# A change to a kernel

A Trainium2 kernel in raw Bass. Each change is traced through the code before it is run; then its result is given, and at the end why.

## The inputs

From the reference program:

~~~python
D_MODEL = 1024
BATCH = 1
SEQ = 1024
DEPTH = 1
DEC_BATCH = 8
DEC_SEQ = 1
PAST_LEN = 8192
PAGE_SIZE = 128
MIX_WIDTH = D_MODEL
SSM_WIDTH = MIX_WIDTH // 2
CONV_WIDTH = MIX_WIDTH - SSM_WIDTH
SSM_GROUP = 16
N_SSM_GROUPS = SSM_WIDTH // SSM_GROUP
SSM_STATE = 64
CONV_K = 3
CONV_HEADS = 8
D_FF = 2816
IN_PROJ_WIDTH = SSM_WIDTH + 3 * CONV_WIDTH
EPS = 1e-6
DT_MIN = 1e-3
DT_MAX = 1e-1
kernel_name = "hymba_s5_shortconv_macaron_step"
~~~

The reference program's inputs, by name, type and shape:

~~~text
x_prompt: float32 [1, 1024, 1024]
x_sample: float32 [8, 1, 1024]
state_ssm_re: float32 [1, 8, 32, 64]
state_ssm_im: float32 [1, 8, 32, 64]
state_conv: float32 [1, 8, 2, 512]
ffn1_norm: float32 [1, 1024]
ffn1_w_gate: float32 [1, 1024, 2816]
ffn1_w_up: float32 [1, 1024, 2816]
ffn1_w_down: float32 [1, 2816, 1024]
mix_norm: float32 [1, 1024]
w_in: float32 [1, 1024, 2048]
ssm_lambda_re: float32 [1, 32, 64]
ssm_lambda_im: float32 [1, 32, 64]
ssm_log_dt: float32 [1, 32]
ssm_b_re: float32 [1, 32, 64, 16]
ssm_b_im: float32 [1, 32, 64, 16]
ssm_c_re: float32 [1, 32, 16, 64]
ssm_c_im: float32 [1, 32, 16, 64]
ssm_d: float32 [1, 512]
ssm_w_glu: float32 [1, 512, 512]
ssm_b_glu: float32 [1, 512]
conv_w: float32 [1, 3, 512]
w_out: float32 [1, 1024, 1024]
ffn2_norm: float32 [1, 1024]
ffn2_w_gate: float32 [1, 1024, 2816]
ffn2_w_up: float32 [1, 1024, 2816]
ffn2_w_down: float32 [1, 2816, 1024]
final_norm: float32 [1024]
~~~

## The kernel

This version passes the check below. Parts that the changes do not touch are left out, as marked.

~~~python
from contextlib import ExitStack
import numpy as np
import concourse.bass as bass
from concourse import mybir
F32 = mybir.dt.float32
F32R = mybir.dt.float32r
ALU = mybir.AluOpType
ACT = mybir.ActivationFunctionType
P = 128
D = 1024
DC = D // P
SEQ = 1024
DEC = 8
S8 = 8
NK = SEQ // S8
NT = SEQ + DEC
TB = 3
TW = NT // TB
QW = TW // 4
XN = TB * DC
FF = 2816
NF = FF // P
W = 512
WC = W // P
# ... lines 25 to 31 left out
YC = DEC + NK
# ... lines 33 to 37 left out
class Unit:
    def __init__(self, slot, before):
        self.slot, self.before = slot, before
    def full(self, bank):
        return 3 * self.before + bank + 1
    def at(self, step):
# ... lines 44 to 62 stand in the diff
    add("buffer", 1)
# ... lines 64 to 71 left out
    for j in range(4):
        add(("y", j), j % 2)
    add("states", 0)
# ... lines 75 to 87 stand in the diff
WEIGHTED += [("glu", j) for j in range(WC)]
# ... lines 89 to 94 stand in the diff
def hybrid_trunk(nc, a, o):
    ctx = ExitStack()
    def sb(name, shape, dt=F32, stack=ctx):
        return stack.enter_context(nc.sbuf_tensor(name, shape, dt))
    def sem(name):
        return ctx.enter_context(nc.semaphore(name))
    def dram(name, shape):
        return nc.dram_tensor(name, shape, F32, kind="Internal").ap()
    with ctx:
        HT = sb("HT", [P, DC, NT])
        RAW = sb("RAW", [P, 3, D])
        WH = sb("WH", [P, 3, D], F32R)
        WL = sb("WL", [P, 3, D], F32R)
        IDENT = sb("IDENT", [P, P])
        ONES = sb("ONES", [P, P])
        S = sb("S", [P, NT])
        T = sb("T", [P, NT])
        GAIN = sb("GAIN", [P, 3, DC])
        EPSC = sb("EPSC", [P, 1])
# ... lines 114 to 119 left out
        RQ = sb("RQ", [QW, 2 * TB, 4])
# ... lines 121 to 131 left out
        HH = sb("HH", [P, 2, NT], F32R)
        HL = sb("HL", [P, 2, NT], F32R)
# ... lines 134 to 139 left out
        R = sb("R", [P, NT])
# ... lines 141 to 157 left out
        XH = sb("XH", [P, DC, NT], F32R)
        XL = sb("XL", [P, DC, NT], F32R)
# ... lines 160 to 186 left out
        AB = [[ctx.enter_context(nc.psum_tensor(f"bank{s}{b}", [P, 512], F32)) for b in range(3)] for s in range(2)]
        DB = [ctx.enter_context(nc.psum_tensor(f"bank_down{b}", [P, 512], F32)) for b in range(2)]
        UD = dram("u_scratch", [W, NT])
# ... lines 190 to 192 left out
        banks_full = [sem("banks_full_0"), sem("banks_full_1")]
        banks_free = [sem("banks_free_0"), sem("banks_free_1")]
        raw_full = [sem(f"raw_full_{s}") for s in range(3)]
        w_hi = [sem(f"w_hi_{s}") for s in range(3)]
        w_split = [sem(f"w_split_{s}") for s in range(3)]
# ... lines 198 to 202 left out
        x_in = [sem(f"x_in_{s}") for s in range(S8 + 1)]
# ... lines 204 to 207 left out
        diag_x = sem("diag_x")
        xt_full = sem("xt_full")
        xt_free = sem("xt_free")
# ... lines 211 to 217 stand in the diff
        sums_done = sem("sums_done")
        rt_done = sem("rt_done")
# ... lines 220 to 225 stand in the diff
        b_in = sem("b_in")
# ... lines 227 to 259 left out
        def cols(tb):
# ... lines 261 to 267 stand in the diff
        x_rows = a["x_prompt"].rearrange("b (k s) d -> (b k) s d", s=S8)
        xs_rows = a["x_sample"].rearrange("b t d -> (b t) d")
        w_in = a["w_in"][0]
        def columns(w, n, k=DC):
            return w.rearrange("(c p) m -> p c m", p=P)[:, 0:k, n * P:(n + 1) * P] if isinstance(n, int) \
                else w.rearrange("(c p) m -> p c m", p=P)[:, 0:k, bass.ds(n * P, P)]
        def weights_of(name):
            what, j = name
            if what == "glu":
                return columns(a["ssm_w_glu"][0], j, WC)
            first = {"u": 0, "xc": W, "gb": 2 * W, "gc": 3 * W}[what] // P
            return columns(w_in, first + j)
        def down_rows(w, f):
            return w[f * P:(f + 1) * P, :] if isinstance(f, int) else w[bass.ds(f * P, P), :]
        @block.sync
        def _(sp):
# ... lines 284 to 296 stand in the diff
            for s in range(2, S8):
                sp.dma_start(X[:, s, :], x_rows[:, s, :]).then_inc(x_in[s], 16)
            sp.dma_start(XD[:, :], xs_rows).then_inc(x_in[S8], 16)
            load(1, 0, columns(a["ffn1_w_up"][0], 0))
# ... lines 301 to 314 stand in the diff
            def store_u(j):
                unit = UNITS[("u", j)]
                sp.wait_ge(banks_free[unit.slot], unit.full(2))
# ... lines 318 to 336 left out
            ug = UD.rearrange("(g c) n -> c g n", c=C16)
# ... lines 338 to 368 left out
            sp.wait_ge(banks_full[unit.slot], unit.full(2))
# ... lines 370 to 378 left out
            sp.dma_start(o["conv_prompt"][0, 0], VO[DEC:DEC + 2, :]).then_inc(small_out, 16)
# ... lines 380 to 388 stand in the diff
            sp.dma_start(GF[:, :], a["final_norm"].rearrange("(o d) -> o d", o=1).to_broadcast([P, D])).then_inc(gf_in, 16)
            y_rows = o["y_prompt"].rearrange("b (k s) d -> (b k) s d", s=S8)
            for s in range(S8 + 1):
# ... lines 392 to 399 left out
        def _(pe):
            def product3(out, wh, wl, xh, xl, first, last):
                pe.matmul(out, wh, xh, start=first, stop=False)
                pe.matmul(out, wh, xl, start=False, stop=False)
                return pe.matmul(out, wl, xh, start=False, stop=last)
            def bank_wait(unit, b):
                if isinstance(unit.before, int) and unit.before == 0:
# ... lines 407 to 412 stand in the diff
                else:
# ... lines 414 to 429 stand in the diff
                    if x_wait is not None:
                        pe.wait_ge(*x_wait[tb])
                    bank_wait(unit, tb)
                    if down is not None:
                        pe.wait_ge(h_ready, 3 * down[0] + tb + 1)
# ... lines 435 to 486 stand in the diff
                    step(i * 2 + 1, 0)
                    step(i * 2 + 2, 1)
                step(NF - 1, 0)
            pe.wait_ge(const_done, 3)
            def x_transpose(s):
                pe.wait_ge(x_in[s], 16)
                for h in range(2):
                    if s > 0:
                        pe.wait_ge(xt_free, 2 * s + h - 1)
                    for c in range(4 * h, 4 * h + 4):
# ... lines 497 to 499 left out
                        else:
# ... lines 501 to 512 stand in the diff
                for s in spreads:
                    x_spread(s)
            def parameters():
                pe.wait_ge(par_set, 3)
                pe.wait_ge(xt_free, 2 * (S8 + 1))
# ... lines 518 to 527 left out
            x_next((3,), (2,))
# ... lines 529 to 537 stand in the diff
                bank_wait(unit, b)
# ... lines 539 to 541 left out
                last.then_inc(banks_full[unit.slot], 1)
            for n in range(8, 12):
                unit, b = UNITS[("tab", n // 3)], n % 3
                bank_wait(unit, b)
# ... lines 546 to 604 left out
            last.then_inc(banks_full[unit.slot], 3)
# ... lines 606 to 610 left out
            for j in range(WC):
                project(UNITS[("glu", j)], WEIGHTS[("glu", j)], ZH, ZL, WC, x_wait=zw if j == 0 else None)
                if j >= 1:
# ... lines 614 to 620 stand in the diff
            for tb in range(TB):
                down_block(d, d % 2, tb)
            for s in range(S8 + 1):
                unit = UNITS[("out", s)]
                bank_wait(unit, 2)
                last_col = (s + 1) * NK if s < S8 else NT
                pe.wait_ge(down_free, TILES * d + DC * -(-last_col // TW))
# ... lines 628 to 631 left out
                last.then_inc(banks_full[unit.slot], 3)
        @block.scalar
        def _(act):
# ... lines 635 to 641 stand in the diff
            def h_hi(d, par, tb, wait):
# ... lines 643 to 645 left out
                act.activation(HH[:, par, cols(tb)], T[:, cols(tb)], ACT.Copy).then_inc(hi_done, 1)
            def upper(k, i):
# ... lines 648 to 654 stand in the diff
                        act.wait_ge(down_free, TILES * d + DC * tb + c + 1)
                        if i >= 3:
                            block, q = divmod(i - 3, DC)
                            act.wait_ge(acc_done, (DC - 1) * (TB * (k - 1) + block) + max(q, 1))
                        act.activation(SQ[:, (i % 3) * TW:(i % 3 + 1) * TW], HT[:, c, cols(tb)], ACT.Square
                                       ).then_inc(sq_done, 1)
# ... lines 661 to 672 stand in the diff
                squares(0, 0, DC)
                squares(1, 0, 5)
# ... lines 675 to 704 stand in the diff
                        h_hi(f + down, par, tb, (banks_free[1], uu.at(f).full(tb)))
                def step(f, par):
                    split_hi(1, f + wu, unit=uu.at(f - 1))
                    if isinstance(f, int) and f == 1:
# ... lines 709 to 719 stand in the diff
# ... lines 720 to 730 left out
# ... lines 731 to 741 stand in the diff
# ... lines 742 to 744 left out
                act.activation(JUNK[0:m, :], src, ACT.Square, accum_out=SS[0:m, s, 0:1]).then_inc(sq_x, 1)
                act.wait_ge(sq_x, s + 1)
# ... lines 747 to 756 stand in the diff
            split_hi(0, 0)
            for s in range(2, 5):
                x_rms(s)
                x_spread(s - 1)
            for i in range(DC):
                upper(0, i)
            x_rms(5)
# ... lines 764 to 770 left out
            for s in range(6, S8 + 1):
                x_spread(s)
# ... lines 773 to 804 stand in the diff
                act.wait_ge(banks_full[unit.slot], unit.full(b))
                take(act, unit, b)
                if n < 8:
                    act.activation(WT[:, 2 * n:2 * n + 2, :, :].rearrange("p g r n -> p (g r n)"), AB[unit.slot][b][:, :],
                                   ACT.Copy).then_inc(banks_free[unit.slot], 1)
                else:
                    if n == 8:
                        act.wait_ge(disc_p, 5)
                    src = AB[unit.slot][b][0:32, :].rearrange("p (g n) -> p g n", n=P)
# ... lines 814 to 828 left out
            for c in range(WC):
# ... lines 830 to 842 left out
                if c == 0:
                    for n, items in enumerate(V_BANKS):
# ... lines 845 to 847 left out
                        src = AB[vu.slot][b][:, 0:len(items) * YC].rearrange("p (q n) -> p q n", n=YC)
# ... lines 849 to 887 left out
            for j in range(WC):
                unit = UNITS[("glu", j)]
                for tb in range(TB):
                    act.wait_ge(banks_full[unit.slot], unit.full(tb))
# ... lines 892 to 894 left out
                    act.activation(S[:, cols(tb)], AB[unit.slot][tb][:, 0:TW], ACT.Sigmoid, bias=BG[:, j:j + 1]
                                   ).then_inc(banks_free[unit.slot], 1)
                for tb in range(TB):
# ... lines 898 to 911 stand in the diff
                m = NK if s < S8 else DEC
                act.wait_ge(banks_full[unit.slot], unit.full(2))
# ... lines 914 to 922 left out
        def _(dve):
            def f(t):
                return t.bitcast(F32)
            def split_lo(slot, n, k=DC):
                dve.wait_ge(w_hi[slot], n + 1)
                dve.tensor_tensor(WL[:, slot, 0:k * P], RAW[:, slot, 0:k * P], f(WH[:, slot, 0:k * P]), ALU.subtract
                                  ).then_inc(w_split[slot], 1)
            def h_lo(d, par, tb):
                dve.wait_ge(hi_done, 3 * d + tb + 1)
                dve.tensor_tensor(HL[:, par, cols(tb)], T[:, cols(tb)], f(HH[:, par, cols(tb)]), ALU.subtract
                                  ).then_inc(h_ready, 1)
# ... lines 934 to 941 left out
            def add_block(d, tb, scale=0.5):
                for j in range(DC):
                    add_tile(d, tb, j, scale)
# ... lines 945 to 954 stand in the diff
                    dve.reciprocal(RQ[:, n, :], RQ[:, n, :]).then_inc(rcp_done, 1)
                    dve.wait_ge(rcp_done, n + 1)
                    for q in range(4):
                        at = tb * TW + q * QW
                        dve.tensor_scalar(R[0:QW, at:at + QW], IDENT[0:QW, 0:QW], RQ[:, n, q:q + 1], None, ALU.mult
                                          ).then_inc(diag_done, 1)
                for tb in range(TB):
                    for j in range(DC):
                        add_tile(d, tb, j, scale)
                        if tb > 0 and j == 5:
# ... lines 965 to 978 stand in the diff
                    dve.wait_ge(banks_full[1], uu.at(n).full(tb))
                    dve.wait_ge(banks_free[0], ug.at(n).full(tb))
# ... lines 981 to 987 stand in the diff
                    split_lo(1, n + wu)
                    split_lo(2, n + (down - 1))
                    for tb in range(TB):
                        add_block(n + (down - 1), tb)
                        mul(n, tb)
                        if tb == 0:
# ... lines 994 to 1001 stand in the diff
# ... lines 1002 to 1012 left out
                split_lo(1, n + wu)
                split_lo(2, n + down - 1)
# ... lines 1015 to 1025 stand in the diff
                    last = dve.tensor_copy(LRI[:, n, :], DB[0][:, 32 * n:32 * n + GP])
# ... lines 1027 to 1029 left out
                for ri in range(2):
                    dve.wait_ge(par_full, 2 + ri)
                    for g2 in range(2):
                        half = slice(g2 * NS, (g2 + 1) * NS)
                        src = DB[1 - ri][half, :].rearrange("p (g e c) -> p g e c", e=2, c=C16)[:, :, g2, :]
                        dve.tensor_scalar(CA[half, :, ri, 0:C16], src, (1.0, -1.0)[ri], None, ALU.mult).then_inc(c_done, 1)
# ... lines 1036 to 1038 left out
            def x_tile(s):
# ... lines 1040 to 1047 left out
                dve.tensor_scalar(R[0:m, s * P:s * P + m], IDENT[0:m, 0:m], RS[0:m, s:s + 1], None, ALU.mult
                                  ).then_inc(diag_x, 1)
# ... lines 1050 to 1060 stand in the diff
            for s in range(2, 5):
                x_tile(s)
            x_scaled(0, 2)
            x_tile(5)
            x_tile(6)
            x_scaled(1, 5)
            x_tile(7)
# ... lines 1068 to 1078 stand in the diff
                    split_lo(2, DOWNC)
            unit = UNITS[("tab", 3)]
            dve.wait_ge(banks_free[unit.slot], unit.full(2))
# ... lines 1082 to 1152 left out
            for j in range(WC):
                unit = UNITS[("glu", j)]
                for tb in range(TB):
                    dve.wait_ge(banks_free[unit.slot], unit.full(tb))
                    dve.wait_ge(h_ready, 3 * (DOWNS + j - 1) + tb + 1)
# ... lines 1158 to 1161 left out
                if j < 2:
                    next_lo(("glu", j + 2))
# ... lines 1164 to 1176 stand in the diff
            for s in range(S8 + 1):
# ... lines 1178 to 1181 left out
                dve.tensor_tensor(SS[0:m, s, 0:1], SS[0:m, s, 0:1], SS[0:m, s, 1:2], ALU.add).then_inc(ss_sum, 1)
# ... lines 1183 to 1194 left out
        def _(pool):
# ... lines 1196 to 1203 left out
            pool.memset(ONES[:, :], 1.0).then_inc(const_done, 1)
            pool.memset(EPSC[:, :], EPS).then_inc(const_done, 1)
# ... lines 1206 to 1212 left out
                           ).then_inc(par_in, 16)
# ... lines 1214 to 1224 stand in the diff
                        i, n = DC * tb + c, TB * (k - 1) + tb
                        pool.wait_ge(sq_done, XN * (k - 1) + i + 1)
                        square = lambda j: SQ[:, (j % 3) * TW:(j % 3 + 1) * TW]
                        if c == 1:
                            ins = pool.tensor_tensor(R[:, cols(tb)], square(i - 1), square(i), ALU.add)
                        else:
                            pool.wait_ge(acc_done, (DC - 1) * n + c - 1)
                            ins = pool.tensor_tensor(R[:, cols(tb)], R[:, cols(tb)], square(i), ALU.add)
                        ins.then_inc(acc_done, 1)
                lower(k, 0, XN)
# ... lines 1235 to 1238 left out
            for ri, name in enumerate(("ssm_c_re", "ssm_c_im")):
                src = a[name][0].rearrange("(q g) c p -> (g c) q p", q=4)
# ... lines 1241 to 1415 left out
    for name, shape in _OUTS:
# ... lines 1417 to 1420 left out
~~~

## The check

Each version is built for the chip and then run in the instruction-level simulator with its race detector on. The run must end, and the outputs must be finite and agree with the reference within bounds. A version can fail by a data race, a semaphore race, a deadlock, NaN or inf, wrong values, a read of memory that it has not written, or a refusal by the build. The simulator fills memory that was never written with NaN and refuses most reads of bytes that still belong to an earlier tile. The race detector takes semaphore waits and drains, with what follows from them, as order. Queue order serves between TensorE's matmuls and transposes, except in the row-tile case below; on another engine it does not order a compute instruction's write after an earlier compute instruction's read, whatever the distance. It also counts as data races, when nothing orders them, two engines on one PSUM bank and 32-partition quadrant, reads included; two matmuls from different row tiles of one tiling mode into one bank and quadrant; and two Pool instructions in which different Q7 cores both read or both write the same 16 partitions, the cores being counted from each operand's start partition. A wait on an engine's compute instruction covers its earlier compute instructions. Most reads of SBUF or PSUM bytes last written under another tensor's name are refused, padding included.

## Change 1, to the kernel above

~~~diff
--- before.py
+++ after.py
@@ -44,19 +44,22 @@
         return Unit(self.slot, self.before + step)
 def plan():
     units, used, weights, loaded = {}, [0, 0], {}, [0, 0, 0]
-    def add(name, slot, weighted=False, times=1):
+    def weigh(name, slot, times=1):
+        weights[name] = (slot, loaded[slot])
+        loaded[slot] += times
+    def add(name, slot, weighted=False, times=1, weights_in=None):
         units[name] = Unit(slot, used[slot])
         used[slot] += times
         if weighted:
-            weights[name] = loaded[slot]
-            loaded[slot] += times
-    for n in range(3):
-        add(("rms", n), 1)
+            weigh(name, slot if weights_in is None else weights_in, times)
     add("gate1", 0, True, NF)
     add("up1", 1, True, NF)
-    add("norm2", 1)
-    for j in range(WC):
-        add(("u", j), j % 2, True)
+    weigh("down1", 2, NF - 1)
+    weigh("last1", 0)
+    for j, slot in enumerate((2, 1, 0, 1)):
+        add(("u", j), j % 2, True, weights_in=slot)
+    weigh("downc", 2, WC)
+    weigh("downs", 2, WC - 1)
     for n in range(4):
         add(("tab", n), n % 2)
     add("carried", 0)
@@ -75,13 +78,21 @@
     add("vout", 1)
     for j in range(WC):
         add(("glu", j), j % 2, True)
-    add("norm3", 1)
+    weigh("last_s", 1)
+    weigh("up2_first", 2)
+    weigh("down2", 2, NF - 1)
     add("gate2", 0, True, NF)
-    add("up2", 1, True, NF)
+    add("up2", 1)
+    weigh("up2_rest", 1, NF - 1)
+    used[1] += NF - 1
+    weigh("last2", 0)
     for s in range(S8 + 1):
         add(("out", s), s % 2)
     return units, weights
 UNITS, WEIGHTS = plan()
+FIRST_UP = {"1": WEIGHTS["up1"], "2": WEIGHTS["up2_first"]}
+UP = {"1": WEIGHTS["up1"][1], "2": WEIGHTS["up2_rest"][1] - 1}
+GATE = {"1": WEIGHTS["gate1"][1], "2": WEIGHTS["gate2"][1]}
 WEIGHTED = [("u", j) for j in range(WC)]
 for _c in range(WC):
     WEIGHTED += [("xc", _c), ("gc", _c), ("gb", _c)]
@@ -89,6 +100,9 @@
 DOWN1, DOWNC, DOWNS, DOWN2 = 0, NF, NF + WC, NF + 2 * WC
 ND = 2 * NF + 2 * WC
 TILES = TB * DC
+def down_weights(d):
+    special = {NF - 1: "last1", DOWNS + WC - 1: "last_s", ND - 1: "last2"}
+    return WEIGHTS[special[d]] if isinstance(d, int) and d in special else (2, d)
 V_ITEMS = 2 * GP
 V_BANKS = [list(range(b, min(b + 3, V_ITEMS))) for b in range(0, V_ITEMS, 3)]
 Y_BANKS = [[0, 1, 2], [3, 4, 5], [6, 7]]
@@ -211,7 +225,7 @@
         par_full = sem("par_full")
         par_free = sem("par_free")
         xn_hi = sem("xn_hi")
-        xn_ready = sem("xn_ready")
+        xn_low = [sem("xn_low_pool"), sem("xn_low_dve")]
         xn_tmp = sem("xn_tmp")
         sq_done = sem("sq_done")
         acc_done = sem("acc_done")
@@ -220,6 +234,8 @@
         rcp_done = sem("rcp_done")
         diag_done = sem("diag_done")
         const_done = sem("const_done")
+        spread_full = sem("spread_full")
+        spread_free = sem("spread_free")
         gain_in = sem("gain_in")
         consts_in = sem("consts_in")
         c_in = sem("c_in")
@@ -261,7 +277,18 @@
             return slice(tb * TW, (tb + 1) * TW)
         def ring(i):
             return (S, T)[i % 6 // 3][:, (i % 3) * TW:(i % 3 + 1) * TW]
+        def by_dve(i):
+            return i % 3 == 2
+        def low_count(k, i):
+            if by_dve(i):
+                return xn_low[1], XN // 3 * k + (i + 1) // 3
+            return xn_low[0], XN // 3 * 2 * k + (i + 1) - (i + 1) // 3
+        def wait_xn(eng, k):
+            eng.wait_ge(*low_count(k, XN - 2))
+            eng.wait_ge(*low_count(k, XN - 1))
         def take(eng, unit, bank=0):
+            if isinstance(unit.before, int) and 3 * unit.before + bank == 0:
+                return
             eng.wait_ge(banks_free[unit.slot], 3 * unit.before + bank)
         def last_tile(d):
             return TILES * (d + 1)
@@ -284,13 +311,12 @@
             def load(slot, n, src):
                 if not (isinstance(n, int) and n == 0):
                     sp.wait_ge(w_split[slot], n)
-                k = src.shape[1] if slot < 2 else DC
-                dst = RAW[:, slot, 0:k * P]
-                if slot < 2:
-                    dst = dst.rearrange("p (c m) -> p c m", m=P)
+                dst = RAW[:, slot, :]
+                if len(src.shape) == 3:
+                    dst = dst.rearrange("p (c m) -> p c m", m=P)[:, 0:src.shape[1]]
                 sp.dma_start(dst, src).then_inc(raw_full[slot], 16)
             def load_named(name):
-                load(UNITS[name].slot, WEIGHTS[name], weights_of(name))
+                load(*WEIGHTS[name], weights_of(name))
             for s in range(2):
                 sp.dma_start(X[:, s, :], x_rows[:, s, :]).then_inc(x_in[s], 16)
             load(0, 0, columns(a["ffn1_w_gate"][0], 0))
@@ -301,14 +327,18 @@
             sp.dma_start(o["conv_sample"][0, :, 0, :], a["state_conv"][0, :, 1, :]).then_inc(small_out, 16)
             load(2, 0, down_rows(a["ffn1_w_down"][0], 0))
             def ffn_rest(which, wg, wu, wd, down):
-                with sp.Fori(1, NF) as f:
-                    load(0, f + WEIGHTS["gate" + which], columns(wg, f))
-                    load(1, f + WEIGHTS["up" + which], columns(wu, f))
+                with sp.Fori(1, NF - 1) as f:
+                    load(0, f + GATE[which], columns(wg, f))
+                    load(1, f + UP[which], columns(wu, f))
                     load(2, f + down, down_rows(wd, f))
+                f = NF - 1
+                load(0, f + GATE[which], columns(wg, f))
+                load(1, f + UP[which], columns(wu, f))
+                load(*WEIGHTS["last" + which], down_rows(wd, f))
             ffn_rest("1", a["ffn1_w_gate"][0], a["ffn1_w_up"][0], a["ffn1_w_down"][0], DOWN1)
             for j in range(2):
                 load_named(("u", j))
-            sp.wait_ge(xn_ready, 2 * XN)
+            wait_xn(sp, 1)
             for ri, name in enumerate(("state_ssm_re", "state_ssm_im")):
                 sp.dma_start(CARR[:, ri, :], a[name][0].rearrange("b (g e) p -> (b g) (e p)", e=2)).then_inc(carr_in, 16)
             sp.dma_start(CBUF[:, :], a["state_conv"][0].rearrange("b r c -> (b r) c")).then_inc(carr_in, 16)
@@ -380,9 +410,9 @@
             for j in range(2, WC):
                 load_named(("glu", j))
                 load(2, DOWNS + j - 1, down_rows(a["w_out"][0], j - 1))
-            load(0, WEIGHTS["gate2"], columns(a["ffn2_w_gate"][0], 0))
-            load(2, DOWNS + 3, down_rows(a["w_out"][0], 3))
-            load(1, WEIGHTS["up2"], columns(a["ffn2_w_up"][0], 0))
+            load(*WEIGHTS["gate2"], columns(a["ffn2_w_gate"][0], 0))
+            load(*WEIGHTS["last_s"], down_rows(a["w_out"][0], 3))
+            load(*WEIGHTS["up2_first"], columns(a["ffn2_w_up"][0], 0))
             load(2, DOWN2, down_rows(a["ffn2_w_down"][0], 0))
             ffn_rest("2", a["ffn2_w_gate"][0], a["ffn2_w_up"][0], a["ffn2_w_down"][0], DOWN2)
             sp.wait_ge(small_out, 16 * 7)
@@ -407,6 +437,7 @@
                     return
                 pe.wait_ge(banks_free[unit.slot], 3 * unit.before + b - 2)
             def down_tile(d, par, tb, j):
+                slot = down_weights(d)[0]
                 tile = TILES * d + DC * tb + j
                 if isinstance(d, int) and d == 0 and tb == 0 and j < 2:
                     pe.wait_ge(par_free, 3)
@@ -414,16 +445,18 @@
                     pe.wait_ge(down_free, tile - 1)
                 out = DB[(DC * tb + j) % 2][:, 0:TW]
                 m = slice(j * P, (j + 1) * P)
-                product3(out, WH[:, 2, m], WL[:, 2, m], HH[:, par, cols(tb)], HL[:, par, cols(tb)], True, True
+                product3(out, WH[:, slot, m], WL[:, slot, m], HH[:, par, cols(tb)], HL[:, par, cols(tb)], True, True
                          ).then_inc(down_full, 1)
             def down_start(d):
-                pe.wait_ge(w_split[2], d + 1)
+                slot, n = down_weights(d)
+                pe.wait_ge(w_split[slot], n + 1)
             def down_block(d, par, tb):
                 pe.wait_ge(h_ready, 3 * d + tb + 1)
                 for j in range(DC):
                     down_tile(d, par, tb, j)
-            def project(unit, weight, xh=XH, xl=XL, k=DC, x_wait=None, xn=None, down=None, after={}):
-                pe.wait_ge(w_split[unit.slot], weight + 1)
+            def project(unit, weight, xh=XH, xl=XL, k=DC, x_wait=None, down=None):
+                slot, number = weight
+                pe.wait_ge(w_split[slot], number + 1)
                 if down is not None:
                     down_start(down[0])
                 for tb in range(TB):
@@ -435,52 +468,65 @@
                     out = AB[unit.slot][tb][:, 0:TW]
                     for c in range(k):
                         m = slice(c * P, (c + 1) * P)
-                        if xn is not None:
-                            pe.wait_ge(xn_ready, XN * xn + DC * tb + c + 1)
-                        last = product3(out, WH[:, unit.slot, m], WL[:, unit.slot, m], xh[:, c, cols(tb)],
+                        last = product3(out, WH[:, slot, m], WL[:, slot, m], xh[:, c, cols(tb)],
                                         xl[:, c, cols(tb)], c == 0, c == k - 1)
                         if c == k - 1:
                             last.then_inc(banks_full[unit.slot], 1)
                         if down is not None:
                             down_tile(down[0], down[1], tb, c)
-                        if (tb, c) in after:
-                            after[tb, c]()
-            def norm_sums(unit, k, tb):
-                bank_wait(unit, tb)
+            def project_two(units, weights, k, after):
+                for slot, number in weights:
+                    pe.wait_ge(w_split[slot], number + 1)
+                for tb in range(TB):
+                    for unit in units:
+                        bank_wait(unit, tb)
+                    for group in (((0, 1),) if tb < TB - 1 else ((0,), (1,))):
+                        for c in range(DC):
+                            m = slice(c * P, (c + 1) * P)
+                            if group[0] == 0:
+                                pe.wait_ge(*low_count(k, DC * tb + c))
+                            for n in group:
+                                slot = weights[n][0]
+                                last = product3(AB[units[n].slot][tb][:, 0:TW], WH[:, slot, m], WL[:, slot, m],
+                                                XH[:, c, cols(tb)], XL[:, c, cols(tb)], c == 0, c == DC - 1)
+                                if c == DC - 1:
+                                    last.then_inc(banks_full[units[n].slot], 1)
+                            if (tb, c) in after:
+                                after[tb, c]()
+            def norm_sums(free, k, tb):
+                pe.wait_ge(banks_free[free.slot], free.full(tb))
                 pe.wait_ge(acc_done, (DC - 1) * (TB * (k - 1) + tb + 1))
                 for q in range(4):
                     at = tb * TW + q * QW
-                    last = pe.matmul(AB[unit.slot][tb][0:QW, TW + q:TW + q + 1], R[:, at:at + QW], ONES[:, 0:1],
+                    last = pe.matmul(AB[1][tb][0:QW, TW + q:TW + q + 1], R[:, at:at + QW], ONES[:, 0:1],
                                      start=True, stop=True)
                 last.then_inc(sums_done, 1)
-            def norm_spread(unit, k, tb):
+            def norm_spread(k, tb):
                 for q in range(4):
                     at = tb * TW + q * QW
                     pe.wait_ge(diag_done, 4 * (TB * (k - 1) + tb) + q + 1)
-                    last = pe.matmul(AB[unit.slot][tb][:, q * QW:(q + 1) * QW], ONES[0:QW, :], R[0:QW, at:at + QW],
+                    last = pe.matmul(AB[1][tb][:, q * QW:(q + 1) * QW], ONES[0:QW, :], R[0:QW, at:at + QW],
                                      start=True, stop=True)
-                last.then_inc(banks_full[unit.slot], 1)
-            def last_down(d, unit, k):
+                last.then_inc(spread_full, 1)
+            def last_down(d, free, k):
                 down_start(d)
                 for tb in range(TB):
                     pe.wait_ge(h_ready, 3 * d + tb + 1)
                     for j in range(DC):
                         down_tile(d, d % 2, tb, j)
                         if tb > 0 and j == 4:
-                            norm_sums(unit, k, tb - 1)
+                            norm_sums(free, k, tb - 1)
                         if tb > 0 and j == DC - 1:
-                            norm_spread(unit, k, tb - 1)
-                return {(0, 3): lambda: norm_sums(unit, k, TB - 1), (1, 0): lambda: norm_spread(unit, k, TB - 1)}
-            def ffn(which, down, xn, after, between):
+                            norm_spread(k, tb - 1)
+                return {(0, 3): lambda: norm_sums(free, k, TB - 1), (1, 0): lambda: norm_spread(k, TB - 1)}
+            def ffn(which, down, k, after, between):
                 ug, uu = UNITS["gate" + which], UNITS["up" + which]
-                wg, wu = WEIGHTS["gate" + which], WEIGHTS["up" + which]
-                project(ug, wg, xn=xn, after=after)
-                project(uu, wu)
+                project_two((ug, uu), (WEIGHTS["gate" + which], FIRST_UP[which]), k, after)
                 if between is not None:
                     between()
                 def step(f, par):
-                    project(ug.at(f), f + wg)
-                    project(uu.at(f), f + wu, down=(f + (down - 1), par))
+                    project(ug.at(f), (0, f + GATE[which]))
+                    project(uu.at(f), (1, f + UP[which]), down=(f + (down - 1), par))
                 step(1, 0)
                 step(2, 1)
                 with pe.Fori(1, (NF - 2) // 2) as i:
@@ -501,12 +547,13 @@
                             last = pe.transpose(DB[h][:, (c % 4) * DEC:(c % 4 + 1) * DEC], XD[:, m], IDENT[0:DEC, 0:DEC])
                     last.then_inc(xt_full, 1)
             def x_spread(s):
-                unit, b = UNITS[("rms", s // 3)], s % 3
                 m = P if s < S8 else DEC
-                bank_wait(unit, b)
+                at = s % 4 * P
+                if s >= 4:
+                    pe.wait_ge(spread_free, s - 3)
                 pe.wait_ge(diag_x, s + 1)
-                pe.matmul(AB[unit.slot][b][:, 0:m], ONES[0:m, :], R[0:m, s * P:s * P + m], start=True, stop=True
-                          ).then_inc(banks_full[unit.slot], 1)
+                pe.matmul(AB[1][2][:, at:at + m], ONES[0:m, :], R[0:m, s * P:s * P + m], start=True, stop=True
+                          ).then_inc(spread_full, 1)
             def x_next(transposes, spreads):
                 for s in transposes:
                     x_transpose(s)
@@ -529,9 +576,10 @@
             x_next((4,), (3,))
             ffn("1", DOWN1, 0, {(0, DC - 1): lambda: x_next((5, 6), (4, 5)), (1, DC - 1): lambda: x_next((7, 8), (6, 7, 8))},
                 parameters)
-            after = last_down(DOWN1 + NF - 1, UNITS["norm2"], 1)
-            for j in range(WC):
-                project(UNITS[("u", j)], WEIGHTS[("u", j)], xn=1 if j == 0 else None, after=after if j == 0 else {})
+            after = last_down(DOWN1 + NF - 1, UNITS["up1"].at(NF - 1), 1)
+            project_two((UNITS[("u", 0)], UNITS[("u", 1)]), (WEIGHTS[("u", 0)], WEIGHTS[("u", 1)]), 1, after)
+            for j in range(2, WC):
+                project(UNITS[("u", j)], WEIGHTS[("u", j)])
             pe.wait_ge(disc_p, 4)
             for n in range(8):
                 unit, b = UNITS[("tab", n // 3)], n % 3
@@ -614,7 +662,7 @@
                     down_start(DOWNS + j - 1)
                     for tb in range(TB):
                         down_block(DOWNS + j - 1, (j - 1) % 2, tb)
-            after = last_down(DOWNS + 3, UNITS["norm3"], 2)
+            after = last_down(DOWNS + 3, UNITS[("glu", 3)], 2)
             ffn("2", DOWN2, 2, after, None)
             d = DOWN2 + NF - 1
             down_start(d)
@@ -635,7 +683,7 @@
             def split_hi(slot, n, k=DC, unit=None, down=None):
                 act.wait_ge(raw_full[slot], (n + 1) * 16)
                 if unit is not None:
-                    act.wait_ge(banks_full[slot], unit.full(2))
+                    act.wait_ge(banks_full[unit.slot], unit.full(2))
                 if down is not None:
                     act.wait_ge(down_full, last_tile(down))
                 act.activation(WH[:, slot, 0:k * P], RAW[:, slot, 0:k * P], ACT.Copy).then_inc(w_hi[slot], 1)
@@ -648,7 +696,10 @@
                 tb, c = divmod(i, DC)
                 act.wait_ge(xn_tmp, XN * k + i + 1)
                 act.activation(XH[:, c, cols(tb)], ring(i), ACT.Copy).then_inc(xn_hi, 1)
-            def norm(unit, k, d, free_unit):
+            def spread(n, columns, src):
+                act.wait_ge(spread_full, n + 1)
+                act.activation(R[:, columns], src, ACT.Copy).then_inc(spread_free, 1)
+            def norm(k, d, free_unit):
                 def squares(tb, first, last):
                     for c in range(first, last):
                         i = DC * tb + c
@@ -661,12 +712,10 @@
                 def root(tb):
                     n = TB * (k - 1) + tb
                     act.wait_ge(sums_done, n + 1)
-                    act.activation(RQ[:, n, :], AB[unit.slot][tb][0:QW, TW:TW + 4], ACT.Sqrt, bias=EPSC[0:QW, :],
+                    act.activation(RQ[:, n, :], AB[1][tb][0:QW, TW:TW + 4], ACT.Sqrt, bias=EPSC[0:QW, :],
                                    scale=1.0 / D).then_inc(rt_done, 1)
-                def spread(tb):
-                    act.wait_ge(banks_full[unit.slot], unit.full(tb))
-                    take(act, unit, tb)
-                    act.activation(R[:, cols(tb)], AB[unit.slot][tb][:, 0:TW], ACT.Copy).then_inc(banks_free[unit.slot], 1)
+                def spread_block(tb):
+                    spread(S8 + 1 + TB * (k - 1) + tb, cols(tb), AB[1][tb][:, 0:TW])
                 def uppers(first, last):
                     for i in range(first, last):
                         upper(k, i)
@@ -675,30 +724,29 @@
                 root(0)
                 squares(1, 5, DC)
                 squares(2, 0, 1)
-                spread(0)
+                spread_block(0)
                 squares(2, 1, 5)
                 root(1)
                 squares(2, 5, DC)
-                spread(1)
+                spread_block(1)
                 for u in free_unit:
                     act.wait_ge(banks_full[u.slot], u.full(2))
                 uppers(0, 6)
                 root(2)
                 uppers(6, DC + 3)
-                spread(2)
+                spread_block(2)
                 uppers(DC + 3, XN)
-            def ffn(which, down, last_next):
+            def ffn(which, down):
                 ug, uu = UNITS["gate" + which], UNITS["up" + which]
-                wg, wu = WEIGHTS["gate" + which], WEIGHTS["up" + which]
-                def silu(f, d):
-                    if isinstance(f, int) and f == 0:
-                        take(act, ug)
-                    for tb in range(TB):
+                wg, wu = GATE[which], UP[which]
+                def silu(f, blocks=range(TB)):
+                    for tb in blocks:
                         act.wait_ge(banks_full[0], ug.at(f).full(tb))
                         if not (isinstance(f, int) and f == 0):
                             act.wait_ge(banks_free[1], uu.at(f - 1).full(tb))
                         else:
-                            act.wait_ge(xn_ready, XN if down == 0 else 3 * XN)
+                            take(act, ug, tb)
+                            wait_xn(act, 0 if down == 0 else 2)
                         act.activation(S[:, cols(tb)], AB[0][tb][:, 0:TW], ACT.Silu).then_inc(banks_free[0], 1)
                 def uppers(f, par):
                     for tb in range(TB):
@@ -709,11 +757,12 @@
                         split_hi(2, down) if down == 0 else split_hi(2, down, down=down - 1)
                     else:
                         split_hi(2, f + (down - 1), down=f + (down - 2))
-                    silu(f, f + down)
+                    silu(f)
                     split_hi(0, f + (wg + 1), unit=ug.at(f))
                     uppers(f, par)
-                silu(0, down)
+                silu(0, (0, 1))
                 split_hi(0, wg + 1, unit=ug)
+                silu(0, (2,))
                 uppers(0, 0)
                 if down == 0:
                     act.wait_ge(lri_done, 3)
@@ -731,11 +780,9 @@
                 f = NF - 1
                 split_hi(1, f + wu, unit=uu.at(f - 1))
                 split_hi(2, f + (down - 1), down=f + (down - 2))
-                silu(f, f + down)
-                if last_next is not None:
-                    split_hi(0, last_next, unit=ug.at(f))
+                silu(f)
+                split_hi(0, WEIGHTS["last" + which][1], unit=ug.at(f))
                 uppers(f, 1)
-                split_hi(2, f + down, down=f + down - 1)
             act.wait_ge(const_done, 3)
             def x_rms(s):
                 src, m = (X[:, s, :], P) if s < S8 else (XD[:, :], DEC)
@@ -747,10 +794,9 @@
                 act.activation(RS[0:m, s:s + 1], SS[0:m, s, 0:1], ACT.Sqrt, bias=EPSC[0:m, :], scale=1.0 / D
                                ).then_inc(sqrt_x, 1)
             def x_spread(s):
-                unit, b = UNITS[("rms", s // 3)], s % 3
                 m = P if s < S8 else DEC
-                act.wait_ge(banks_full[unit.slot], unit.full(b))
-                act.activation(R[:, s * P:s * P + m], AB[unit.slot][b][:, 0:m], ACT.Copy).then_inc(banks_free[unit.slot], 1)
+                at = s % 4 * P
+                spread(s, slice(s * P, s * P + m), AB[1][2][:, at:at + m])
             x_rms(0)
             x_rms(1)
             x_spread(0)
@@ -773,32 +819,35 @@
             for i in range(2 * DC, XN):
                 upper(0, i)
             split_hi(1, 0)
-            ffn("1", DOWN1, WEIGHTS[("u", 0)])
-            split_hi(1, WEIGHTS[("u", 1)], unit=UNITS["up1"].at(NF - 1))
+            ffn("1", DOWN1)
+            split_hi(*WEIGHTS[("u", 0)], down=DOWN1 + NF - 2)
+            split_hi(*WEIGHTS[("u", 1)], unit=UNITS["up1"].at(NF - 1))
             act.wait_ge(disc_p, 4)
-            norm(UNITS["norm2"], 1, NF - 1, [UNITS["gate1"].at(NF - 1), UNITS["up1"].at(NF - 1)])
+            norm(1, NF - 1, [UNITS["gate1"].at(NF - 1), UNITS["up1"].at(NF - 1)])
             def evict(unit, tb, dst):
                 act.wait_ge(banks_full[unit.slot], unit.full(tb))
                 take(act, unit, tb)
                 act.activation(dst[:, cols(tb)], AB[unit.slot][tb][:, 0:TW], ACT.Copy).then_inc(banks_free[unit.slot], 1)
             def next_split(name):
                 i = WEIGHTED.index(name)
-                slot = UNITS[name].slot
-                before = [w for w in WEIGHTED[:i] if UNITS[w].slot == slot]
+                slot, number = WEIGHTS[name]
+                before = [w for w in WEIGHTED[:i] if WEIGHTS[w][0] == slot]
                 k = WC if name[0] == "glu" else DC
-                split_hi(slot, WEIGHTS[name], k, unit=UNITS[before[-1]])
+                split_hi(slot, number, k, unit=UNITS[before[-1]])
             for j in range(WC):
                 unit = UNITS[("u", j)]
                 dst = (S, T)[j % 2]
                 if j >= 2:
                     act.wait_ge(u_out[j - 2], 16)
                 if j == 0:
-                    act.wait_ge(xn_ready, 2 * XN)
+                    split_hi(*WEIGHTS[("u", 2)], down=DOWN1 + NF - 1)
+                    wait_xn(act, 1)
                 for tb in range(TB):
                     evict(unit, tb, dst)
-                next_split(WEIGHTED[j + 2])
                 if j == 0:
-                    split_hi(2, DOWNC, down=DOWNC - 1)
+                    split_hi(2, DOWNC, unit=unit)
+                else:
+                    next_split(WEIGHTED[j + 2])
             act.wait_ge(down_full, last_tile(DOWN1 + NF - 1))
             for n in range(12):
                 unit, b = UNITS[("tab", n // 3)], n % 3
@@ -898,14 +947,14 @@
                     h_hi(DOWNS + j, j % 2, tb, (gate_done, 3 * j + tb + 1))
                 if j < 2:
                     next_split(("glu", j + 2))
+                if j == 3:
+                    split_hi(*WEIGHTS["last_s"], unit=UNITS[("glu", 3)])
                 if j >= 1:
                     split_hi(2, DOWNS + j, down=DOWNS + j - 1)
                 if j == 2:
-                    split_hi(0, WEIGHTS["gate2"], unit=UNITS[("glu", 2)])
-                if j == 3:
-                    split_hi(1, WEIGHTS["up2"], unit=UNITS[("glu", 3)])
-            norm(UNITS["norm3"], 2, DOWNS + 3, [UNITS[("glu", 3)]])
-            ffn("2", DOWN2, None)
+                    split_hi(*WEIGHTS["gate2"], unit=UNITS[("glu", 2)])
+            norm(2, DOWNS + 3, [UNITS[("glu", 3)]])
+            ffn("2", DOWN2)
             act.wait_ge(h_ready, 3 * ND)
             for s in range(S8 + 1):
                 unit = UNITS[("out", s)]
@@ -945,10 +994,21 @@
             def scaled(k, i):
                 tb, c = divmod(i, DC)
                 if i >= 6:
-                    dve.wait_ge(xn_ready, XN * k + i - 5)
+                    dve.wait_ge(*low_count(k, i - 6))
                 dve.scalar_tensor_tensor(ring(i), HT[:, c, cols(tb)], GAIN[:, k, c:c + 1], R[:, cols(tb)], ALU.mult,
                                          ALU.mult).then_inc(xn_tmp, 1)
-            def norm(unit, k, d, scale):
+            def lower(k, i):
+                tb, c = divmod(i, DC)
+                dve.wait_ge(xn_hi, XN * k + i + 1)
+                dve.tensor_tensor(XL[:, c, cols(tb)], ring(i), f(XH[:, c, cols(tb)]), ALU.subtract
+                                  ).then_inc(xn_low[1], 1)
+            def normalised(k, tb):
+                for i in range(DC * tb, DC * (tb + 1) + 2):
+                    if i < DC * (tb + 1):
+                        scaled(k, i)
+                    if i - 2 >= DC * tb and by_dve(i - 2):
+                        lower(k, i - 2)
+            def norm(k, d, scale):
                 def diagonals(tb):
                     n = TB * (k - 1) + tb
                     dve.wait_ge(rt_done, n + 1)
@@ -965,14 +1025,13 @@
                             diagonals(tb - 1)
                 dve.wait_ge(h_ready, 3 * d + 3)
                 for tb in range(TB):
-                    dve.wait_ge(banks_free[unit.slot], unit.full(tb))
-                    for c in range(DC):
-                        scaled(k, DC * tb + c)
+                    dve.wait_ge(spread_free, S8 + 1 + TB * (k - 1) + tb + 1)
+                    normalised(k, tb)
                     if tb == 0:
                         diagonals(2)
-            def ffn(which, down, last_next):
+            def ffn(which, down):
                 ug, uu = UNITS["gate" + which], UNITS["up" + which]
-                wg, wu = WEIGHTS["gate" + which], WEIGHTS["up" + which]
+                wg, wu = GATE[which], UP[which]
                 def mul(n, tb):
                     if isinstance(n, int) and n == 0:
                         take(dve, uu, tb)
@@ -981,7 +1040,7 @@
                     if not (isinstance(n, int) and n == 0):
                         dve.wait_ge(h_ready, 3 * (n + (down - 1)) + tb + 1)
                     else:
-                        dve.wait_ge(xn_ready, XN if down == 0 else 3 * XN)
+                        wait_xn(dve, 0 if down == 0 else 2)
                     dve.tensor_tensor(T[:, cols(tb)], AB[1][tb][:, 0:TW], S[:, cols(tb)], ALU.mult
                                       ).then_inc(banks_free[1], 1)
                 def step(n, par):
@@ -994,8 +1053,9 @@
                             split_lo(0, n + (wg + 1))
                     for tb in range(TB):
                         h_lo(n + down, par, tb)
-                split_lo(0, wg + 1)
-                for tb in range(TB):
+                for tb in range(TB):
+                    if tb == 2:
+                        split_lo(0, wg + 1)
                     mul(0, tb)
                 for tb in range(TB):
                     h_lo(down, 0, tb)
@@ -1015,11 +1075,11 @@
                 for tb in range(TB):
                     add_block(n + down - 1, tb)
                     mul(n, tb)
-                    if tb == 0 and last_next is not None:
-                        split_lo(0, last_next)
-                for tb in range(TB):
-                    h_lo(n + down, 1, tb)
-                split_lo(2, n + down)
+                    if tb == 0:
+                        split_lo(*WEIGHTS["last" + which])
+                    else:
+                        h_lo(n + down, 1, tb - 1)
+                h_lo(n + down, 1, TB - 1)
             def parameters():
                 dve.wait_ge(par_full, 1)
                 for n in range(3):
@@ -1050,11 +1110,9 @@
             def x_scaled(tb, last_tile):
                 if tb == 0:
                     dve.wait_ge(gain_in, 48)
-                unit = UNITS[("rms", last_tile // 3)]
-                dve.wait_ge(banks_free[unit.slot], unit.full(last_tile % 3))
+                dve.wait_ge(spread_free, last_tile + 1)
                 dve.wait_ge(xt_free, 2 * last_tile + 2)
-                for c in range(DC):
-                    scaled(0, DC * tb + c)
+                normalised(0, tb)
             x_tile(0)
             x_tile(1)
             split_lo(0, 0)
@@ -1068,11 +1126,12 @@
             x_tile(8)
             x_scaled(2, 8)
             split_lo(1, 0)
-            ffn("1", DOWN1, WEIGHTS[("u", 0)])
-            split_lo(1, WEIGHTS[("u", 1)])
-            norm(UNITS["norm2"], 1, DOWN1 + NF - 1, 0.5)
+            ffn("1", DOWN1)
+            split_lo(*WEIGHTS[("u", 0)])
+            split_lo(*WEIGHTS[("u", 1)])
+            norm(1, DOWN1 + NF - 1, 0.5)
             def next_lo(name):
-                split_lo(UNITS[name].slot, WEIGHTS[name], WC if name[0] == "glu" else DC)
+                split_lo(*WEIGHTS[name], WC if name[0] == "glu" else DC)
             for j in range(WC):
                 next_lo(WEIGHTED[j + 2])
                 if j == 0:
@@ -1164,13 +1223,13 @@
                 if j >= 1:
                     for tb in range(TB):
                         add_block(DOWNS + j - 1, tb, 1.0)
+                        if tb == 0 and j == 3:
+                            split_lo(*WEIGHTS["last_s"])
                     split_lo(2, DOWNS + j)
                 if j == 2:
-                    split_lo(0, WEIGHTS["gate2"])
-                if j == 3:
-                    split_lo(1, WEIGHTS["up2"])
-            norm(UNITS["norm3"], 2, DOWNS + 3, 1.0)
-            ffn("2", DOWN2, None)
+                    split_lo(*WEIGHTS["gate2"])
+            norm(2, DOWNS + 3, 1.0)
+            ffn("2", DOWN2)
             for tb in range(TB):
                 add_block(DOWN2 + NF - 1, tb)
             dve.wait_ge(gf_in, 16)
@@ -1214,11 +1273,13 @@
             pool.dma_start(TMP[64:64 + GP, 0, 0:2], a["ssm_log_dt"][0].rearrange("(g e) -> g e", e=2)).then_inc(dt_in, 16)
             def lower(k, first, last):
                 for i in range(first, last):
+                    if by_dve(i):
+                        continue
                     tb, c = divmod(i, DC)
                     pool.wait_ge(xn_hi, XN * k + i + 1)
                     pool.tensor_tensor(XL[:, c, cols(tb)], ring(i), XH[:, c, cols(tb)].bitcast(F32), ALU.subtract
-                                       ).then_inc(xn_ready, 1)
-                pool.wait_ge(xn_ready, XN * k + last)
+                                       ).then_inc(xn_low[0], 1)
+                pool.wait_ge(*low_count(k, last - 1 if not by_dve(last - 1) else last - 2))
             def norm(k):
                 for tb in range(TB):
                     for c in range(1, DC):
~~~

### Trace

1. The diff in order.
- `plan()`: drops units `rms`, `norm2`, `norm3`; gives weights as (slot, number); puts `last1` in slot 0, `u0` in slot 2, `last_s` in slot 1, `up2_first` in slot 2, `last2` in slot 0. `down_weights` maps `last1`, `last_s` and `last2`.
- Semaphores: `xn_ready` becomes `xn_low[0..1]`; `spread_full` and `spread_free` are new.
- Helpers: `by_dve`, `low_count`, `wait_xn`, and an early return in `take`.
- Sync: `load` shapes, load slots, peeled last trip of `ffn_rest`.
- PE: `project_two`, `norm_sums`, `norm_spread`, `x_spread`; spreads of the first norm all go to `AB[1][2]`.
- Scalar: `spread`, `norm`, `silu` by blocks, moved splits.
- Vector: `lower`, `normalised`, moved splits.
- Pool: `lower` skips every third tile.

2. Weight numbers. Slot 0: gate1 0..21, last1 22, u2 23. Slot 1: up1 0..21, u1 22, u3 23. Slot 2: down1 0..20, u0 21, downc 22..25, downs 26..28, up2_first 29, down2 from 30. `DOWNC`=22, `DOWNS`=26 and `DOWN2`=30 agree. In slot 1, if last_s is N, up2_rest starts at N+1 and `UP["2"]`=N, so trip f=1 gives N+1. The numbers agree with `w_split`, `w_hi` and `raw_full`.

3. Counts of the split low halves. `low_count(0, i)`: i=0 gives pool 1, i=1 pool 2, i=2 vector 1, i=3 pool 4-1=3, i=22 pool 23-7=16, i=23 vector 8. For k=1, tile 23 gives 8+8=16. Each semaphore has one incrementing engine, so no other increment can meet a wait. `scaled` waits on i-6, which has the same residue modulo 3 and is the previous user of the ring part. This closes.

4. Could `normalised` stall Vector against Scalar? At i=10 Vector runs `lower(8)`, which needs `xn_hi` at 9, and Scalar needs `xn_tmp` at 9, already issued. In the second norm `root(2)` needs `sums_done` 3, from hook (0,3), which needs only tiles 0..3, covered by `uppers(0, 6)`. `spread_block(2)` needs hook (1,0), which needs tile 8, covered by `uppers(6, DC + 3)` and by `diagonals(2)` issued before `normalised(1)`. No cycle is found.

5. Slot reuse at the first FFN's end. u0 overwrites slot 2 after `down=DOWN1 + NF - 2`, the last down block there. u2 overwrites slot 0 after `last_tile(DOWN1 + NF - 1)`, the last read of last1. `DOWNC` overwrites slot 2 after u0's bank 2 is full. All reads are covered. The u2 split now precedes u0's eviction; whether Sync loads u2 before `store_u(0)` is in left-out lines, so that point stays open.

6. Norm 2 and norm 3 banks. `norm_sums` and `norm_spread` use `AB[1][tb]`, one bank per block. `norm_sums` waits on `free.full(tb)`. `norm_spread` follows `diag_done`, which follows `rt_done`, so the square root has read the bank. `project_two` writes `AB[1][tb]` after `low_count(k, DC * tb)`, which follows `spread_free` for that block. Closed.

7. Spreads of the first norm. PE:
`if s >= 4: pe.wait_ge(spread_free, s - 3)`, then `pe.wait_ge(diag_x, s + 1)`, then a matmul into `AB[1][2][:, at:at + m]` with `at = s % 4 * P`.
Scalar: `act.wait_ge(spread_full, n + 1)`, then a copy out of the same bank, then `spread_free` + 1.
The columns are s=0 at 0, 1 at 128, 2 at 256, 3 at 384, 4 at 0 again. Four 128-column fp32 pieces fill one 2 KiB bank, so the data do not overlap. The bank does: does anything keep PE's write of s+1 apart from Scalar's read of s?

8. Last trips: `x_next((7, 8), (6, 7, 8))` does both transposes, then spreads 6, 7, 8. Spread 6 waits for `spread_free` 3, spread 7 for 4, spread 8 for 5. Scalar's read of spread 6 raises `spread_free` to 7. So spread 7's matmul may run while the read of spread 6 is in flight.

9. Could `diag_x` >= 8 imply that read? `diag_x` comes from Vector's `x_tile(7)`, which needs the root of tile 7 from Scalar. Scalar ends with `for s in range(6, S8 + 1): x_spread(s)`, with no `x_rms` between 6, 7 and 8. If `x_rms(7)` came after that loop, Scalar's spread 7 would wait on itself; it must come earlier. Nothing Vector supplies for tile 7 can therefore follow Scalar's read of 6. The transposes' `xt_free` waits precede spread 6's own matmul, so they cannot follow a read that needs that matmul. The pair is unordered.

10. The same at the start: Scalar issues `x_rms(0)`, `x_rms(1)`, `x_spread(0)`. `diag_x` 2 depends on `x_rms(1)` only, ahead of the read of spread 0. Spread 2 needs `x_rms(2)`, but Scalar reads spread 1 after it. Spread 3 needs `x_rms(3)`, and the read of spread 2 follows that. Below s=4 there is no `spread_free` wait. Some PE lines of the start are left out, yet PE's printed `x_next((3,), (2,))` waits at most for `xt_free` 6 and `diag_x` 3, both met without the read of spread 1 as far as printed. Spread 4 against read 3 is closed: hook (0,7) follows tile 7, whose `upper` comes after Scalar's `x_spread(3)`.

11. The removed units spread s over banks `s % 3` and used `bank_wait`, so neighbours lay in different banks. The Trainium skill's PSUM page says that two engines in the same bank and 32-partition quadrant collide even at disjoint columns, TensorE write against ScalarE read included. Each spread writes all 128 partitions from a `[m, P]` ONES operand, and the read covers all four quadrants.

12. Is the later write of `AB[1][2]` by `project_two` at tb=2 safe? It follows `low_count(0, 16)`, whose `scaled` waits for `spread_free` 9, so every spread read is over. Closed, and it does not help the spreads among themselves.

13. The new accesses are legal: Scalar reads PSUM, Vector subtracts SBUF tiles, PE writes PSUM. The possible load-order cycle in step 5 lies much later and rests on unseen lines. The unordered bank pair in steps 8 to 10 belongs to the first norm, near the start, and the printed waits leave it open on every schedule. The forecast is a PSUM bank conflict between PE's next spread and Scalar's copy of the previous one in `AB[1][2]`.

Verdict before the run: it fails with a data race (chance of passing: 5 in 100).

### Result

The version failed with a data race.

~~~text
PsumBankConflict: PSUM bank conflict (core 0): PE WRITE(bank12) and the earlier Activation READ(bank12) both use PSUM bank 5, partitions 0-31, and nothing orders them: the earlier instruction is Activation instruction #5 and engine PE is only synchronized with Activation instructions through #4.
Prior Instruction I-6485 : ACT Activation wait:S[spread_full]>=1 out=[dt.float32@R_set:[[1032, 128], [1, 128]]] in=[dt.float32@bank12_set:[[512, 128], [1, 128]], 0, 1, 0] func=ActivationFunctionType.Copy  update:S[spread_free]++1
Current Instruction I-360 :  PE Matmult wait:S[diag_x]>=2 out=[dt.float32@bank12_set+128:[[512, 128], [1, 128]]] in=[dt.float32@R_set+128:[[1032, 128], [1, 128]], dt.float32@ONES_set:[[128, 128], [1, 128]]] start_tensor_calc=True stop_tensor_calc=True tile_size=(128, 128) tile_position=(0, 0)  update:S[spread_full]++1
~~~

## Trying a fix

Steps 7 to 10 found it. I-360 is spread 1, PE writing columns 128 to 255 of bank12 after `diag_x` 2; I-6485 is Scalar's read of spread 0. A repair that keeps the spreads in `AB[1][2]` must place every earlier read before each write, which `spread_free` at `s` supplies.

~~~diff
--- before.py
+++ after.py
@@ -550,6 +550,6 @@
                 m = P if s < S8 else DEC
                 at = s % 4 * P
-                if s >= 4:
-                    pe.wait_ge(spread_free, s - 3)
+                if s > 0:
+                    pe.wait_ge(spread_free, s)
                 pe.wait_ge(diag_x, s + 1)
                 pe.matmul(AB[1][2][:, at:at + m], ONES[0:m, :], R[0:m, s * P:s * P + m], start=True, stop=True
~~~

Spread s now starts after Scalar's copies 0 to s-1, so `AB[1][2]` has one user at a time. The new risk is a wait cycle. Scalar's copy of spread s-1 needs an already issued matmul, and the printed work before it needs nothing from spread s, so a cycle is unlikely despite the left-out lines. The earlier split of `u2` against Sync's left-out load order remains the larger risk. Chance of passing: 69 in 100.

The patched version deadlocked.

~~~text
DeadlockException: Deadlock detected!
simulate(): machine quiescent with 28 timeline(s) still parked — deadlock:
  core 0 I-10223: parked on SemWait { wait: SyncWait { sync_type: semaphore, id: 136, ant_name: Some("xn_hi"), wait_mode: sem_ge_imm, wait_value: Some(10), wait_reg: None }, receive_overhead_ns: 35 }
  core 0 I-10225: parked on DeviceAcquire { device: Engine { engine: Pool, component: WAIT_STAGE }, role: OTHER, parts: DeviceParts { mask: 65535, mode: 0 } }
  core 0 I-10227: parked on DeviceAcquire { device: Engine { engine: Pool, component: WAIT_STAGE }, role: OTHER, parts: DeviceParts { mask: 65535, mode: 0 } }
  core 0 I-10229: parked on DeviceAcquire { device: Engine { engine: Pool, component: WAIT_STAGE }, role: OTHER, parts: DeviceParts { mask: 65535, mode: 0 } }
[cut]
~~~

### A second try, on top of the first

The first fault is gone: no bank conflict is reported, and a deadlock that it hid now shows. The message, cut after four timelines, has Pool parked on `xn_hi` 10, the high half of tile 9; tile 8 is Vector's, so the second block may not have begun. `project_two` waits for both weights before its first product, so PE needs `w_split[1]` 1. Vector gives that in `split_lo(1, 0)`, after `x_scaled(2, 8)`, and Scalar's `split_hi(1, 0)` also follows every `upper`. But `x_scaled(1, 5)` needs `spread_free` 6, so spreads 4 and 5, which PE issues only in hook (0, 7) inside `project_two`. That closes a cycle, whatever the spread wait. Both halves must be split before the work that needs the hook: on Scalar before the first uppers, on Vector before `x_tile(5)`. `u1` and `up2_first` are already split before their norms' spreads.

~~~diff
--- before.py
+++ after.py
@@ -805,4 +805,5 @@
                 x_rms(s)
                 x_spread(s - 1)
+            split_hi(1, 0)
             for i in range(DC):
                 upper(0, i)
@@ -819,5 +820,4 @@
             for i in range(2 * DC, XN):
                 upper(0, i)
-            split_hi(1, 0)
             ffn("1", DOWN1)
             split_hi(*WEIGHTS[("u", 0)], down=DOWN1 + NF - 2)
@@ -1120,4 +1120,5 @@
                 x_tile(s)
             x_scaled(0, 2)
+            split_lo(1, 0)
             x_tile(5)
             x_tile(6)
@@ -1126,5 +1127,4 @@
             x_tile(8)
             x_scaled(2, 8)
-            split_lo(1, 0)
             ffn("1", DOWN1)
             split_lo(*WEIGHTS[("u", 0)])
~~~

Sync issues the load of `up1` with no wait on a split, so `split_hi(1, 0)` and then `split_lo(1, 0)` can run before the hook, and PE reaches spreads 4 and 5. Each is moved, not added, so `w_hi` and `w_split` keep their counts. The remaining risk is the later load order in Sync's left-out lines: Scalar now splits `u2` before evicting `u0`. A load of `u2` behind `store_u(0)` would deadlock there. Chance of passing: 70 in 100.

The patched version passed the check.

The run confirms both patches together, in the simulator and not on a chip. It also ends step 5's doubt about the `u2` load. This is a cure. It gives up overlap of a spread's matmul with the previous copy, but keeps `AB[1][2]` for the spreads. Try 2's "on Scalar before the first uppers" is one choice: after tile 7's upper would also do. Moving Scalar's split alone was not run.

## Why change 1 failed

The deciding rule for the first fault is that a bank and 32-partition quadrant may not be used by two engines unordered, even at disjoint columns. The check and the Trainium skill's PSUM page both state it. In the passing kernel, neighbouring spreads lay in different banks (`s % 3`), and `bank_wait` guarded reuse of a bank.

The second fault has another rule, which follows from in-order waits: a wait may not stand ahead of work that the awaited engine needs first. Before the change, `project(ug, wg, xn=xn, after=after)` waited only for the gate's weight and ran the hooks. `project(uu, wu)` asked for the `up1` weight after them, so the late split was harmless. `project_two` joined the two waits in front of the hooks. The printed part of the deadlock message names only Pool, so this cycle is read from the code; the second patch, which only moves the two splits, bears it out.

A chip would be exposed to the bank pair too. The skill page reports an error and mostly wrong data for the reader when such accesses overlap. Whether this pair overlaps in time on a chip was not tried.

The trace in hindsight. The forecast was right. Step 7 raised the same-bank question, and step 10 decided it with "`diag_x` 2 depends on `x_rms(1)` only, ahead of the read of spread 0", the reported pair. Step 8's later pair, spread 7 against the read of 6, is the same fault but was not reported. The patched version closes it with a wait for `spread_free` >= 7.

The trace missed the deadlock. Step 4's "No cycle is found" compared Vector with Scalar and, for PE, looked at hooks of the second norm; it left out the `w_split[1]` wait ahead of hook (0, 7) in the first. Step 2 checked the weight numbers, not when each split comes.

Step 10 leaned partly on left-out PE lines at the start, and step 9 inferred where `x_rms(7)` stands. Step 5 left open whether Sync loads `u2` before `store_u(0)`. The patched version keeps that split order and ends, so the order does not deadlock.

To carry over. When a change gathers PSUM pieces from several banks into one bank at disjoint columns, check that each TensorE write is ordered, by its own wait or by what follows from others, after the other engine's reads of earlier pieces in the same bank and quadrant, not only after the last read of the same columns. When it merges two products into one loop, check that every wait moved to the front can be met before the hooks inside the loop run.
